# A change to a kernel

A Trainium2 kernel in raw Bass. Each change is traced through the code before it is run; then its result is given, and at the end why.

## The inputs

From the reference program:

~~~python
D_MODEL = 1024
BATCH = 1
SEQ = 256
DEPTH = 1
D_MIX = D_MODEL
HG_WIDTH = D_MIX // 2
HG_DK = 128
HG_DV = 128
HG_HEADS = HG_WIDTH // HG_DV
HG_CHUNK = 64
NSA_WIDTH = D_MIX - HG_WIDTH
NSA_DH = 64
NSA_HEADS = NSA_WIDTH // NSA_DH
NSA_KV_HEADS = 2
NSA_GROUP = NSA_HEADS // NSA_KV_HEADS
CMP_LEN = 32
CMP_STRIDE = 16
SLC_LEN = 64
SLC_TOPK = 16
WIN = 512
Q_BLOCK = 128
PLE_DIM = 256
PEER_HEADS = 8
PEER_NKEYS = 128
PEER_N = PEER_NKEYS * PEER_NKEYS
PEER_DKEY = 256
PEER_TOPK = 16
PEER_TOKEN_BLOCK = 128
EPS = 1e-6
KV_WIDTH = NSA_KV_HEADS * NSA_DH
SPLIT_SIZES = (HG_WIDTH, HG_WIDTH, HG_WIDTH, HG_WIDTH, NSA_WIDTH,
               KV_WIDTH, KV_WIDTH, KV_WIDTH, KV_WIDTH, KV_WIDTH, KV_WIDTH, 3 * NSA_HEADS)
SPLIT_POINTS = tuple(int(v) for v in np.cumsum(SPLIT_SIZES)[:-1])
D_IN = int(sum(SPLIT_SIZES))
DEPTH_2 = 2
SB_HEADS = 8
SB_HEAD_DIM = 64
SB_WIDTH = SB_HEADS * SB_HEAD_DIM
RET_HEADS = 4
RET_HEAD_DIM = 128
RET_WIDTH = RET_HEADS * RET_HEAD_DIM
def setup_inputs(seed=0):
    out = dict(first_inputs(seed))
    for name, value in second_inputs(seed + 1).items():
        if name != "x":
            out[name + "_2"] = value
    return out
def setup_inputs(seed=0):
    import zlib
    import numpy as np
    out = dict(_drawn_inputs(seed))
    spreads = {}
    factors = {'hg_lb_logits': 4.315,
     'hg_out_norm': 3.004,
     'nsa_q_norm': 2.741,
     'nsa_k_norm': 2.976,
     'ple_gate_norm': 8.0,
     'sb_q_gain_2': 8.0,
     'sb_k_gain_2': 8.0,
     'ret_out_gain_2': 7.243,
     'gla_b_alpha_2': 3.708,
     'gla_out_gain_2': 7.808,
     'ffn_norm_g_2': 3.412,
     'ffn_conv_b_2': 8.0}
    for name, (base, spread) in spreads.items():
        noise = np.random.default_rng([zlib.crc32(name.encode()), seed]).standard_normal(out[name].shape)
        drawn = base * np.exp(spread * noise) if base else spread * noise
        out[name] = __import__('jax').numpy.asarray(drawn.astype(out[name].dtype))
    for name, factor in factors.items():
        out[name] = (out[name] * factor).astype(out[name].dtype)
    return out
~~~

## The kernel

This version passes the check below. Parts that the changes do not touch are left out, as marked.

~~~python
from contextlib import ExitStack
import numpy as np
import concourse.bass as bass
from concourse import mybir
F32 = mybir.dt.float32
U32 = mybir.dt.uint32
I32 = mybir.dt.int32
ALU = mybir.AluOpType
ACT = mybir.ActivationFunctionType
X = mybir.AxisListType.X
P = 128
T, D = 256, 1024
TT, KD = T // P, D // P
EPS = 1e-6
BIG = 1e30
CH = 64
NCH = T // CH
HH, DK = 4, 128
HG_DV, GLA_DV = 128, 256
NH, NG, DH = 8, 2, 64
CMP_LEN, CMP_STRIDE = 32, 16
NCMP = (T - CMP_LEN) // CMP_STRIDE + 1
PH, NK, TOPK = 8, 128, 16
PAIRS = PH * TOPK
GATHER_SLOTS = 8
GBODY = 2 * TOPK
DFF = 2816
FT = DFF // P
FCH = FT // 2
HQ, HF, HI, HGT, NQ, NKC, NVC, NKS, NVS, NKW, NVW, NGATE, D_IN1 = (
    0, 512, 1024, 1536, 2048, 2560, 2688, 2816, 2944, 3072, 3200, 3328, 3352)
RING = 3
G_MIX, G_OUT1, G_PLE, G_MIX2, G_FFN2 = 0, 8, 16, (24, 40), (32, 48)
G_OUT2, G_OUT3, G_SBQ, G_SBK, G_NQ, G_KC, G_KS, G_KW, G_LB, G_BAL = 56, 64, 72, 73, 74, 75, 76, 77, 78, 86
G_ROWS, G_ONE = 90, 56
CW_ROWS = 4 * FT
C_COLS = {}
_at = 0
for _name, _n in (("ident", P), ("dist", TT * T), ("cbias", TT * NH * NCMP), ("cmask", TT * NCMP),
                  ("cos", TT * 64), ("sin", TT * 64), ("decay", HH * T), ("negstrict", P), ("negones", P),
                  ("sbmask", P), ("causal", CH), ("sel", NH * NCMP), ("blk", NH), ("iota", TOPK)):
    C_COLS[_name] = (_at, _at + _n)
    _at += _n
C_WIDTH = _at
SIDE = (0, 384)
SLOPES = [2.0 ** (-8.0 * (i + 1) / NH) for i in range(NH)]
def shape_constants():
    c = np.zeros((P, C_WIDTH), np.float32)
    def put(name, a):
        lo, hi = C_COLS[name]
        c[:a.shape[0], lo:hi] = a.reshape(a.shape[0], -1)
# ... lines 52 to 75 left out
    put("iota", np.tile(np.arange(TOPK, dtype=np.float32), (P, 1)))
    return c
def weight_chunks():
    out = [("w_in", c) for c in range(7)] + [("w_out", c) for c in range(2)]
    out += [("peer_wq", c) for c in range(4)] + [("ple_proj", 0)] + [("ple_gate_w", c) for c in range(2)]
    out += [("even_w_in", c) for c in range(7)] + [("even_w_out", c) for c in range(2)]
    out += [("up0", c) for c in range(FCH)] + [("down0", c) for c in range(FCH)]
    out += [("odd_w_in", c) for c in range(7)] + [("odd_w_out", c) for c in range(2)]
    out += [("up1", c) for c in range(FCH)] + [("down1", c) for c in range(FCH)]
    return out
CHUNKS = weight_chunks()
CHUNK_AT = {}
for _i, (_n, _c) in enumerate(CHUNKS):
    CHUNK_AT.setdefault(_n, _i)
def bank_plan():
    used, plan, turn = [0, 0], [], 0
    for name, c in CHUNKS:
        if name.startswith("down") or name == "ple_proj":
            plan.append((None, tuple(used)))
            if c == FCH - 1 or name == "ple_proj":
                used = [used[0] + 1, used[1] + 1]
        else:
            plan.append((turn, tuple(used)))
            used[turn] += 1
            turn = 1 - turn
    return plan
PLAN = bank_plan()
ROOTS = ["mix1", "nsa_qk", "hg", "kc", "nsa_o", "peer", "ple", "mix2a", "sbqk", "ret", "ffn2a", "mix2b", "gla", "ffn2b"]
TURNS = ["mix1", "out1", "peer", "ple", "mix2a", "out2", "ffn2a", "mix2b", "out3", "ffn2b"]
TURN_GAIN = {"mix1": G_MIX, "out1": G_OUT1, "peer": None, "ple": G_PLE, "mix2a": G_MIX2[0], "out2": G_OUT2,
             "ffn2a": G_FFN2[0], "mix2b": G_MIX2[1], "out3": G_OUT3, "ffn2b": G_FFN2[1]}
NORMS = ["mix1", "peer", "ple", "mix2a", "ffn2a", "mix2b", "ffn2b"]
N_ROW_DMAS = 39
def two_blocks(nc, a, consts, out):
    with ExitStack() as ctx:
        def sb(name, shape, dt=F32):
            return ctx.enter_context(nc.sbuf_tensor(name, shape, dt))
        def sem(name):
            return ctx.enter_context(nc.semaphore(name))
# ... lines 115 to 126 left out
        cst = sb("cst", [P, C_WIDTH])
        gcol = sb("gcol", [P, 96])
        cw = sb("cw", [P, 2, CW_ROWS])
        pe_col = sb("pe_col", [P, 2, CMP_LEN])
# ... lines 131 to 152 left out
        ps = ctx.enter_context(nc.psum_tensor("ps", [P, 8, 512], F32))
        psf = ps[:].rearrange("p b n -> p (b n)")
        ident = cst[:, slice(*C_COLS["ident"])]
        def cview(name):
            return cst[:, slice(*C_COLS[name])]
        def block(i, n=1):
            return arena[:, i:i + n, :].rearrange("p a n -> p (a n)")
        def grid(ap, b, c):
            return ap.rearrange("p (b c) -> p b c", b=b, c=c)
        def tokens(lo, n, tt=None):
            v = proj[:].rearrange("p (t n) -> p t n", t=TT)
            return v[:, :, lo:lo + n] if tt is None else v[:, tt, lo:lo + n]
        def pair(turn):
            return psf[:, turn * 1024:(turn + 1) * 1024]
        gbc = block(7)
        vblock = state[0:NH * NCMP, 0, 512:1024].rearrange("p (h d) -> p h d", h=NH)
        pc = state[:, 1, 512:512 + TT * NH * NCMP].rearrange("p (t n) -> p t n", t=TT)
        pcT = state[0:NH * NCMP, 2, 512:512 + TT * P].rearrange("p (t n) -> p t n", t=TT)
        p_raw, pT = grid(proj[:, 6144:6656], TT, T), grid(proj[:, 6656:7168], 2, T)
        rows = mixed[:].rearrange("p a n -> p (a n)")
        g_rows, cw_rows, pe_rows = rows[:, 0:P], grid(rows[:, P:3 * P], 2, P), grid(rows[:, 3 * P:5 * P], 2, P)
        w1 = wX[:].rearrange("p (k l m) -> p k l m", k=2, l=CMP_LEN)
        keys_raw, keysT = grid(wX[:, 0:2048], 16, P), grid(wX[:, 2048:4096], 16, P)
        ple = grid(wX[:, 0:2048], TT, D)
        gain_in, consts_in, x_in, rows_blank, rows_in, w1_in, small_in, keys_in, p_in = map(sem, (
            "gain_in", "consts_in", "x_in", "rows_blank", "rows_in", "w1_in", "small_in", "keys_in", "p_in"))
        chunk_loaded = [sem(f"chunk_loaded{i}") for i in range(RING)]
        chunk_done = sem("chunk_done")
        pair_read = [sem("pair_read0"), sem("pair_read1")]
        cols_turned, cols_ready = sem("cols_turned"), sem("cols_ready")
        h_ready, ss_ready, var_ready, std_ready = map(sem, ("h_ready", "ss_ready", "var_ready", "std_ready"))
        src_ready, turn_done, xT_ready = map(sem, ("src_ready", "turn_done", "xT_ready"))
# ... lines 185 to 188 left out
        cl_a_done, cl_a_ready, cl_k2_turned, cl_k2_ready = map(sem, (
            "cl_a_done", "cl_a_ready", "cl_k2_turned", "cl_k2_ready"))
# ... lines 191 to 215 left out
        for layer in range(2):
            weights[f"up{layer}"] = a["ffn_w_up_2"][layer].rearrange("(k p) (u n) -> p k u n", p=P, u=2)
            weights[f"down{layer}"] = a["ffn_w_down_2"][layer].rearrange("(k p) n -> p k n", p=P)
        def chunk_width(name, c):
            return min(512, weights[name].shape[2] - 512 * c)
        def slot(i):
            return ring[:, i % RING, :]
        def product_slot(i):
            name, c = CHUNKS[i]
            n = chunk_width(name, c)
            return slot(i)[:, 0:KD * n].rearrange("p (k n) -> p k n", k=KD)
        def read_out(i, side=None):
            turn_, used = PLAN[i]
            if turn_ is None:
                turn_ = side
            return pair_read[turn_], used[turn_] + 1
        def after(name):
            return {"mix1": (x_in, 16), "peer": read_out(CHUNK_AT["w_out"] + 1), "ple": (h_ready, 1),
                    "mix2a": (h_ready, 2), "ffn2a": read_out(CHUNK_AT["even_w_out"] + 1),
                    "mix2b": read_out(CHUNK_AT["down0"] + FCH - 1, 1),
                    "ffn2b": read_out(CHUNK_AT["odd_w_out"] + 1),
                    "end": read_out(CHUNK_AT["down1"] + FCH - 1, 1)}[name]
        blockctx = ctx.enter_context(nc.Block())
        @blockctx.sync
        def _(sp):
            sp.dma_start(h[:], a["x"][0].rearrange("(t p) d -> p t d", p=P)).then_inc(x_in, 16)
            for i, (name, c) in enumerate(CHUNKS):
                if i >= RING:
                    sp.wait_ge(chunk_done, i - RING + 1)
                if name == "ple_proj":
                    dst, src = slot(i)[:, 0:2048].rearrange("p (k n) -> p k n", k=2), a["ple_proj"][0].rearrange("(k p) n -> p k n", p=P)
                    sp.dma_start(dst, src).then_inc(chunk_loaded[i % RING], 16)
                elif name.startswith("up"):
                    dst = slot(i).rearrange("p (u k n) -> p u k n", u=2, k=KD)
                    sp.dma_start(dst, weights[name][:, :, :, 256 * c:256 * c + 256].rearrange("p k u n -> p u k n")).then_inc(chunk_loaded[i % RING], 16)
                elif name.startswith("down"):
                    dst = slot(i)[:, 0:2048].rearrange("p (k n) -> p k n", k=2)
                    sp.dma_start(dst, weights[name][:, 2 * c:2 * c + 2, :]).then_inc(chunk_loaded[i % RING], 16)
                else:
                    n = chunk_width(name, c)
                    sp.dma_start(product_slot(i), weights[name][:, :, 512 * c:512 * c + n]).then_inc(chunk_loaded[i % RING], 16)
            sp.wait_ge(*after("end"))
            sp.dma_start(out[0].rearrange("(t p) d -> p t d", p=P), h[:]).then_inc(out_stored, 16)
            sp.wait_ge(out_stored, 16)
        @blockctx.tensor
        def _(pe):
            mm = nc.tensor.matmul
            def turn(name):
                n = TURNS.index(name)
                src = mixed if name.startswith("out") else hn
                pe.wait_ge(src_ready, n + 1)
                for b in range(4):
                    for k in (2 * b, 2 * b + 1):
                        for tt in range(TT):
                            last = nc.tensor.transpose(ps[:, 4 + b, (k % 2) * T + tt * P:(k % 2) * T + (tt + 1) * P],
                                                       src[:, tt, k * P:(k + 1) * P], ident)
                    last.then_inc(turn_done, 1)
                pe.wait_ge(xT_ready, 4 * (n + 1))
            def begin(i):
                turn_, used = PLAN[i]
                pe.wait_ge(chunk_loaded[i % RING], 16 * (i // RING + 1))
                for side in (0, 1):
                    if turn_ in (None, side) and used[side]:
                        pe.wait_ge(pair_read[side], used[side])
            def by_tokens(i, lo, n, col0):
                w = product_slot(i)
                for tt in range(TT):
                    o = psf[:, 1024 * PLAN[i][0] + 512 * tt + col0:][:, 0:n]
                    for k in range(KD):
                        last = mm(o, xT[:, k, tt * P:(tt + 1) * P], w[:, k, lo:lo + n], start=(k == 0), stop=(k == KD - 1))
                return last
            def by_features(i, tiles, m=P):
                w = product_slot(i)
                for j in range(tiles):
                    o = psf[0:m, 1024 * PLAN[i][0] + T * j:][:, 0:T]
                    for k in range(KD):
                        last = mm(o, w[:, k, j * P:j * P + m], xT[:, k, :], start=(k == 0), stop=(k == KD - 1))
                return last
            def chunked_linear(n, dv, q1, k1, q2, k2, value, add_banks, o_banks):
                pe.wait_ge(cl_ready, n + 1)
                for hd in range(HH):
                    for tt in range(TT):
                        for cc in range(2):
                            at = slice(tt * P + cc * CH, tt * P + cc * CH + CH)
                            last = mm(ps[CH * cc:CH * cc + CH, 4, (hd * TT + tt) * CH:(hd * TT + tt + 1) * CH],
                                      k1[:, hd, at], q1[:, hd, at], start=True, stop=True, skip_group_check=True)
                last.then_inc(cl_a_done, 1)
                for tt in range(TT):
                    for hd in range(HH):
                        last = nc.tensor.transpose(ps[:, 5 + tt, hd * P:(hd + 1) * P], k2[:, hd, tt * P:(tt + 1) * P], ident)
                    last.then_inc(cl_k2_turned, 1)
                pe.wait_ge(cl_a_ready, n + 1)
                for c in range(NCH - 1):
                    tt, cc = c // 2, c % 2
                    pe.wait_ge(cl_k2_ready, 2 * n + tt + 1)
                    if c == 2:
                        pe.wait_ge(cl_state_ready, 3 * n + 1)
                    if c == 1:
                        pe.wait_ge(cl_k2_ready, 2 * n + 2)
                    for hd in range(HH):
                        o = psf[:, 512 * add_banks[c][hd * dv // 512] + hd * dv % 512:][:, 0:dv]
                        last = mm(o, k2tok[CH * cc:CH * cc + CH, tt, hd * DK:(hd + 1) * DK],
                                  value(tt, hd)[CH * cc:CH * cc + CH, :], start=True, stop=True)
                    last.then_inc(cl_add_done, 1)
                for tt in range(TT):
                    for hd in range(HH):
                        o = psf[:, 512 * o_banks[tt][hd * dv // 512] + hd * dv % 512:][:, 0:dv]
                        last = mm(o, aTm[:, hd * TT + tt, :], value(tt, hd), start=True, stop=False, skip_group_check=True)
                        for cc in range(2):
                            c = 2 * tt + cc
                            if c:
                                pe.wait_ge(cl_state_ready, 3 * n + c)
                                last = mm(o[CH * cc:CH * cc + CH, :], q2[:, hd, c * CH:(c + 1) * CH],
                                          state[:, c - 1, hd * dv:(hd + 1) * dv], start=False, stop=True, skip_group_check=True)
                    last.then_inc(cl_o_done, 1)
            def head_turns(n, src, count, bank0):
                for j in range(count):
                    for tt in range(TT):
                        last = nc.tensor.transpose(ps[:, bank0 + j // 2, (j % 2) * T + tt * P:(j % 2) * T + (tt + 1) * P],
                                                   src(j, tt), ident)
                    if j % 2:
                        last.then_inc(qk_turned, 1)
            pe.wait_ge(consts_in, 16)
            pe.wait_ge(rows_in, 16 * N_ROW_DMAS)
            nc.tensor.transpose(ps[:, 0, 0:G_ROWS], g_rows[0:G_ROWS, :], ident[0:G_ROWS, 0:G_ROWS])
            for layer in range(2):
                nc.tensor.transpose(ps[:, 0, 128 + 128 * layer:128 + 128 * layer + CW_ROWS],
                                    cw_rows[0:CW_ROWS, layer, :], ident[0:CW_ROWS, 0:CW_ROWS])
            for kind in range(2):
                last = nc.tensor.transpose(ps[:, 1, CMP_LEN * kind:CMP_LEN * (kind + 1)],
                                           pe_rows[0:CMP_LEN, kind, :], ident[0:CMP_LEN, 0:CMP_LEN])
            last.then_inc(cols_turned, 1)
            pe.wait_ge(cols_ready, 1)
            turn("mix1")
            i0 = CHUNK_AT["w_in"]
            for c in range(7):
                begin(i0 + c)
                if c < 2:
# ... lines 354 to 358 left out
                        o = psf[:, 1024 * PLAN[i0 + c][0] + 512 + T * tt:][:, 0:T]
                        for k in range(KD):
                            last = mm(o, xT[:, k, tt * P:(tt + 1) * P], w[:, k, T:2 * T], start=(k == 0), stop=(k == KD - 1))
                else:
                    last = by_tokens(i0 + c, 0, chunk_width("w_in", c), 0)
                last.then_inc(chunk_done, 1)
            for side in (0, 1):
                pe.wait_ge(pair_read[side], PLAN[i0 + 7][1][side])
            chunked_linear(0, HG_DV, grid(block(6), HH, T), grid(block(7), HH, T), grid(block(3), HH, T), grid(block(1), HH, T),
                           lambda tt, hd: tokens(HI + hd * HG_DV, HG_DV, tt), [[7], [0], [1]], [[2], [3]])
            kd = block(0).rearrange("p (t a g d) -> p t a g d", t=TT, a=2, g=NG)
            pe.wait_ge(qk_ready, 1)
            pe.wait_ge(cl_state_ready, 3)
            head_turns(0, lambda j, tt: tokens(NQ + j * P, P, tt) if j < 4 else kd[:, tt, (j - 4) // 2, (j - 4) % 2, :], 8, 4)
            pe.wait_ge(blk_ready, 1)
            pe.wait_ge(w1_in, 64)
            blkT = block(7)[:, 0:2 * CMP_LEN * NCMP].rearrange("p (k l n) -> p k l n", k=2, l=CMP_LEN)
            for kind in range(2):
# ... lines 377 to 382 left out
            pe.wait_ge(hid_ready, 1)
            pe.wait_ge(small_in, 32)
            for kind in range(2):
                for g in range(NG):
# ... lines 387 to 398 left out
            def half(hd):
                return slice(DH * (hd % 2), DH * (hd % 2) + DH)
# ... lines 401 to 405 left out
            def scores(u):
                tt, hd = u // NH, u % NH
                nk = (tt + 1) * P
                if u >= 2:
                    pe.wait_ge(s_shift, u - 1)
                for kind in range(2):
                    last = mm(ps[:, 4 + u % 2, kind * T:kind * T + nk], qT[half(hd), hd // 2, tt * P:(tt + 1) * P],
                              kT[half(hd), kind, hd // (NH // NG), 0:nk], start=True, stop=True)
                last.then_inc(s_done, 1)
# ... lines 415 to 449 left out
            def plain_product(name, n):
                i1 = CHUNK_AT[name]
                for c in range(n):
                    begin(i1 + c)
                    by_tokens(i1 + c, 0, 512, 0).then_inc(chunk_done, 1)
            turn("out1")
            pe.wait_ge(o_read, 2)
            plain_product("w_out", 2)
            pe.wait_ge(keys_in, 16)
            for hc in range(2 * PH):
                last = nc.tensor.transpose(psf[:, 2048 + hc * P:2048 + (hc + 1) * P], keys_raw[:, hc, :], ident)
# ... lines 461 to 470 left out
            for tt in range(TT):
# ... lines 472 to 475 left out
                last.then_inc(sk_done, 1)
            pe.wait_ge(p_in, 16)
            i1 = CHUNK_AT["ple_proj"]
            begin(i1)
# ... lines 480 to 507 left out
            def sticks(u):
                at = slice(DH * (u % 2), DH * (u % 2) + DH)
                mm(ps[:, 4 + u % 2, 0:T], skT[at, u // 2, 0:P], sqT[at, u // 2, :], start=True, stop=True)
                mm(ps[:, 4 + u % 2, T:T + P], skT[at, u // 2, P:T], sqT[at, u // 2, P:T], start=True, stop=True).then_inc(sb_z, 1)
# ... lines 512 to 552 left out
            plain_product("even_w_out", 2)
            def conv_ffn(layer):
                turn("ffn2" + "ab"[layer])
                i1 = CHUNK_AT[f"up{layer}"]
                for c in range(FCH):
                    begin(i1 + c)
                    w = slot(i1 + c).rearrange("p (u k n) -> p u k n", u=2, k=KD)
                    for u in range(2):
                        for f in range(2):
                            o = psf[:, 1024 * PLAN[i1 + c][0] + 512 * u + T * f:][:, 0:T]
                            for k in range(KD):
                                last = mm(o, w[:, u, k, f * P:(f + 1) * P], xT[:, k, :], start=(k == 0), stop=(k == KD - 1))
                    last.then_inc(chunk_done, 1)
                i1 = CHUNK_AT[f"down{layer}"]
                gT = grid(proj[:, 0:FT * T], FT, T)
                for c in range(FCH):
                    begin(i1 + c)
                    pe.wait_ge(*read_out(CHUNK_AT[f"up{layer}"] + c))
                    w = slot(i1 + c)[:, 0:2048].rearrange("p (k n) -> p k n", k=2)
                    for tt in range(TT):
                        for half_ in range(2):
                            for k in range(2):
                                last = mm(ps[:, 2 * tt + half_, :], gT[:, 2 * c + k, tt * P:(tt + 1) * P], w[:, k, 512 * half_:512 * half_ + 512],
                                          start=(c == 0 and k == 0), stop=(c == FCH - 1 and k == 1), skip_group_check=True)
                    last.then_inc(chunk_done, 1)
# ... lines 578 to 589 left out
            for side in (0, 1):
                pe.wait_ge(pair_read[side], PLAN[i1 + 7][1][side])
            pe.wait_ge(small_in, 32)
            for hd in range(HH):
                last = mm(psf[:, 4 * 512 + T * hd:][:, 0:T], walpha[:, hd * DK:(hd + 1) * DK], gaT[:], start=True, stop=True)
# ... lines 595 to 602 left out
            conv_ffn(1)
        @blockctx.scalar
        def _(act):
            do = nc.scalar.activation
            def squares(name):
                n = NORMS.index(name)
                act.wait_ge(*after(name))
                for tt in range(TT):
                    last = do(hn[:, tt, :], h[:, tt, :], ACT.Square, accum_out=ss[:, 2 * n + tt:2 * n + tt + 1])
                last.then_inc(ss_ready, 1)
            def root(name, w, p=P):
                k = ROOTS.index(name)
                act.wait_ge(var_ready, k + 1)
                do(std[0:p, k, 0:w], var[0:p, k, 0:w], ACT.Sqrt).then_inc(std_ready, 1)
            def turn(name):
                n, g = TURNS.index(name), TURN_GAIN[name]
                for b in (2, 3):
                    act.wait_ge(turn_done, 4 * n + b + 1)
                    for k in (2 * b, 2 * b + 1):
                        col = G_ONE if g is None else g + k
                        last = do(xT[:, k, :], ps[:, 4 + b, (k % 2) * T:(k % 2 + 1) * T], ACT.Copy, scale=gcol[:, col:col + 1])
                    last.then_inc(xT_ready, 1)
            def chunk(i):
                act.wait_ge(chunk_done, i + 1)
                return pair(PLAN[i][0]).rearrange("p (t n) -> p t n", t=TT)
            def copy_tokens(i, col, n=512):
                src = chunk(i)
                do(tokens(col, n), src[:, :, 0:n], ACT.Copy).then_inc(pair_read[PLAN[i][0]], 1)
            def decays(n):
                act.wait_ge(cl_diff, 2 * n + 1)
                if n == 0:
                    do(block(6), block(5), ACT.Exp)
                    do(block(7), block(5), ACT.Exp, scale=-1.0)
                else:
                    do(block(7), block(4), ACT.Exp, scale=-1.0)
                do(block(3), block(4), ACT.Exp)
                do(dec[:, n, :], grid(block(4), HH * NCH, CH)[:, :, CH - 1], ACT.Exp).then_inc(cl_exp, 1)
            def last_decay(n):
                act.wait_ge(cl_diff, 2 * n + 2)
                do(block(1), block(5), ACT.Exp).then_inc(cl_exp, 1)
            def keys_to_tokens(n):
                for tt in range(TT):
                    act.wait_ge(cl_k2_turned, 2 * n + tt + 1)
                    do(k2tok[:, tt, :], ps[:, 5 + tt, :], ACT.Copy).then_inc(cl_k2_ready, 1)
            squares("mix1")
            root("mix1", TT)
            turn("mix1")
            act.wait_ge(lb_in, 1)
            do(lbw[:, 1:3, :], lbw[:, 1:3, :], ACT.Exp).then_inc(lb_exp, 1)
            i0 = CHUNK_AT["w_in"]
            act.wait_ge(chunk_done, i0 + 1)
# ... lines 654 to 673 left out
            for b, g in enumerate((G_NQ, G_NQ, G_KS, G_KW)):
                act.wait_ge(qk_turned, b + 1)
                dst = block(2)[:, 512 * b:512 * b + 512] if b < 2 else block(6)[:, 512 * (b - 2):512 * (b - 1)]
                do(dst, ps[:, 4 + b, :], ACT.Copy, scale=gcol[:, g:g + 1]).then_inc(qk_read, 1)
            act.wait_ge(hid_done, 1)
            for g in range(NG):
# ... lines 680 to 684 left out
            def exps(u):
                tt, hd = u // NH, u % NH
                nk = (tt + 1) * P
                act.wait_ge(s_shift, u + 1)
                for kind in range(2):
                    e = block(0)[:, (u % 2) * 512 + kind * T:][:, 0:nk]
                    last = do(e, e, ACT.Exp, bias=nmx[:, u, kind:kind + 1], accum_out=sums[:, tt, kind, hd:hd + 1])
                last.then_inc(s_exp, 1)
# ... lines 693 to 715 left out
            do(pT.rearrange("p k t -> p (k t)"), ps[:, 0, :], ACT.Copy).then_inc(pleT_ready, 1)
            act.wait_ge(chunk_done, CHUNK_AT["ple_proj"] + 1)
            for side in (0, 1):
                do(ple[:, side, :], pair(side), ACT.Copy).then_inc(pair_read[side], 1)
            for tt in range(TT):
                act.wait_ge(rows_used, GATHER_SLOTS + PAIRS * (tt + 1))
# ... lines 722 to 738 left out
            for b, g in enumerate((G_SBQ, G_SBQ, G_SBK, G_SBK)):
                act.wait_ge(qk_turned, 4 + b + 1)
                do(block(b // 2)[:, 512 * (b % 2):512 * (b % 2) + 512], ps[:, 4 + b, :], ACT.Copy,
                   scale=gcol[:, g:g + 1]).then_inc(qk_read, 1)
            for b in range(4):
                act.wait_ge(qk_turned, 8 + b + 1)
                do(block(2, 2)[:, 512 * b:512 * b + 512], ps[:, b, :], ACT.Copy).then_inc(qk_read, 1)
            W = T + P
# ... lines 747 to 769 left out
            turn("out2")
            def conv_ffn(layer):
                name = "ffn2" + "ab"[layer]
                squares(name)
                root(name, TT)
                turn(name)
                for c in range(FCH):
                    act.wait_ge(conv_ready, layer * FCH + c + 1)
                    e = block(c % 2)[:, 0:512]
                    do(e, e, ACT.Silu).then_inc(conv_silu, 1)
# ... lines 780 to 811 left out
        def _(dve):
            v = nc.vector
            links = [0]
            def link(ins):
                links[0] += 1
                ins.then_inc(dve_chain, 1)
                dve.wait_ge(dve_chain, links[0])
            def rsqrt(name, src, w, p=P, width=None):
                k = ROOTS.index(name)
                v.tensor_scalar(var[0:p, k, 0:w], src, 1.0 / width, EPS, ALU.mult, ALU.add).then_inc(var_ready, 1)
                dve.wait_ge(std_ready, k + 1)
                link(v.reciprocal(rstd[0:p, k, 0:w], std[0:p, k, 0:w]))
                return rstd[0:p, k, 0:w]
            def norm(name, gain=None):
                n = NORMS.index(name)
                dve.wait_ge(ss_ready, n + 1)
                r = rsqrt(name, ss[:, 2 * n:2 * n + 2], TT, width=D)
                for tt in range(TT):
                    ins = v.tensor_scalar(hn[:, tt, :], h[:, tt, :], r[:, tt:tt + 1], None, ALU.mult)
                    if tt and gain is None:
                        ins.then_inc(src_ready, 1)
                    elif tt:
                        link(ins)
                if gain is not None:
                    dve.wait_ge(gain_in, 16)
                    v.tensor_tensor(hn[:], hn[:], gain.unsqueeze(1).broadcast_to((P, TT, D)), ALU.mult).then_inc(src_ready, 1)
            def turn(name):
                n, g = TURNS.index(name), TURN_GAIN[name]
                for b in (0, 1):
                    dve.wait_ge(turn_done, 4 * n + b + 1)
                    for k in (2 * b, 2 * b + 1):
                        col = G_ONE if g is None else g + k
                        ins = v.tensor_scalar(xT[:, k, :], ps[:, 4 + b, (k % 2) * T:(k % 2 + 1) * T], gcol[:, col:col + 1], None, ALU.mult)
                    ins.then_inc(xT_ready, 1)
            def residual(name, n=2):
                i1 = CHUNK_AT[name]
                for c in range(n):
                    dve.wait_ge(chunk_done, i1 + c + 1)
                    o = h[:, :, 512 * c:512 * (c + 1)]
                    v.tensor_tensor(o, o, pair(PLAN[i1 + c][0]).rearrange("p (t n) -> p t n", t=TT), ALU.add)\
                        .then_inc(pair_read[PLAN[i1 + c][0]], 1)
            def over(ap, shape):
                return ap.unsqueeze(len(shape) - 1).broadcast_to(shape)
# ... lines 855 to 873 left out
            def chunk_states(n, dv, add_banks):
                dve.wait_ge(cl_a_done, n + 1)
                for cc in range(2):
                    part = slice(CH * cc, CH * cc + CH)
                    mask = cview("causal").bitcast(I32)[part].unsqueeze(1).broadcast_to((CH, HH * TT, CH))
                    ins = v.copy_predicated(aTm[part, :, part], mask, grid(ps[part, 4, :], HH * TT, CH))
                ins.then_inc(cl_a_ready, 1)
                for c in range(NCH - 1):
                    dve.wait_ge(cl_add_done, 3 * n + c + 1)
                    for hd in range(HH):
                        new = psf[:, 512 * add_banks[c][hd * dv // 512] + hd * dv % 512:][:, 0:dv]
                        o = state[:, c, hd * dv:(hd + 1) * dv]
                        if c == 0:
                            ins = v.tensor_copy(o, new)
                        else:
                            ins = v.scalar_tensor_tensor(o, state[:, c - 1, hd * dv:(hd + 1) * dv], dec[:, n, hd * NCH + c:hd * NCH + c + 1],
                                                         new, ALU.mult, ALU.add)
                    ins.then_inc(cl_state_ready, 1)
                    dve.wait_ge(cl_state_ready, 3 * n + c + 1)
            def heads_rms(name, x, sq, n, w):
                link(v.tensor_tensor(sq, x, x, ALU.mult))
                k = ROOTS.index(name)
                link(v.tensor_reduce(std[:, k, 0:n], grid(sq, n, w), X, ALU.add))
                return rsqrt(name, std[:, k, 0:n], n, width=w)
            v.memset(aTm[:], 0.0)
            link(v.memset(reset[:], 1.0))
            v.memset(grid(reset[:], HH * NCH, CH)[:, :, 0], 0.0)
            dve.wait_ge(cols_turned, 1)
            link(v.tensor_copy(gcol[:, 0:G_ROWS], ps[:, 0, 0:G_ROWS]))
            for col in (G_SBQ, G_NQ):
                v.tensor_scalar(gcol[:, col:col + 1], gcol[:, col:col + 1], DH ** -0.5, None, ALU.mult)
            v.tensor_copy(cw[:], grid(ps[:, 0, 128:384], 2, 128)[:, :, 0:CW_ROWS])
            v.tensor_copy(pe_col[:], grid(ps[:, 1, 0:2 * CMP_LEN], 2, CMP_LEN)).then_inc(cols_ready, 1)
            dve.wait_ge(cols_ready, 1)
            norm("mix1")
            l0, l1 = gcol[:, G_LB:G_LB + HH], gcol[:, G_LB + HH:G_LB + 2 * HH]
            link(v.tensor_tensor(lbw[:, 0, :], l0, l1, ALU.max))
            v.tensor_tensor(lbw[:, 1, :], l0, lbw[:, 0, :], ALU.subtract)
            v.tensor_tensor(lbw[:, 2, :], l1, lbw[:, 0, :], ALU.subtract).then_inc(lb_in, 1)
# ... lines 913 to 929 left out
            v.tensor_scalar(block(2), block(1), -1.0, 1.0, ALU.mult, ALU.add)
            chunk_decays(0)
            dve.wait_ge(sig_ready, 3)
            gate = tokens(HGT, 512)
            src = pair(PLAN[i0 + 3][0]).rearrange("p (t n) -> p t n", t=TT)
            v.tensor_tensor(gate, src, gate, ALU.mult).then_inc(pair_read[PLAN[i0 + 3][0]], 1)
            chunk_states(0, HG_DV, [[7], [0], [1]])
            dve.wait_ge(*read_out(i0 + 6))
            dve.wait_ge(*read_out(i0 + 5))
            dve.wait_ge(*read_out(i0 + 4))
            k = ROOTS.index("nsa_qk")
            sq = block(4, 2)[:, 0:TT * 768].rearrange("p (t n) -> p t n", t=TT)
            for lo, n, at in ((NQ, 512, 0), (NKS, 128, 512), (NKW, 128, 640)):
# ... lines 943 to 1012 left out
            def shift(u):
                tt, hd = u // NH, u % NH
                nk = (tt + 1) * P
                dve.wait_ge(s_done, u + 1)
                s_ = grid(block(0)[:, (u % 2) * 512:(u % 2 + 1) * 512], 2, T)[:, :, 0:nk]
                d_ = grid(cview("dist"), TT, T)[:, tt, 0:nk].unsqueeze(1).broadcast_to((P, 2, nk))
                link(v.scalar_tensor_tensor(s_, d_, -SLOPES[hd], grid(ps[:, 4 + u % 2, :], 2, T)[:, :, 0:nk], ALU.mult, ALU.add))
                v.tensor_reduce(nmx[:, u, :], s_, X, ALU.max, negate=True).then_inc(s_shift, 1)
# ... lines 1021 to 1149 left out
            dve.wait_ge(*read_out(i1))
            dve.wait_ge(*read_out(i1 + 1))
            k = ROOTS.index("sbqk")
            for tt in range(TT):
# ... lines 1154 to 1160 left out
            ins.then_inc(qk_ready, 1)
            dve.wait_ge(*read_out(i1 + 3))
            dve.wait_ge(*read_out(i1 + 4))
            shape = (P, 2 * HH, 64)
            for tt in range(TT):
# ... lines 1166 to 1180 left out
            W = T + P
            def diagonal(ap):
                return grid(ap, 3, P)[:, 0:3:2, :]
# ... lines 1184 to 1221 left out
            residual("even_w_out")
            def conv_ffn(layer):
                name = "ffn2" + "ab"[layer]
                norm(name)
                turn(name)
                i1 = CHUNK_AT[f"up{layer}"]
                gT = grid(proj[:, 0:FT * T], FT, T)
                for c in range(FCH):
                    dve.wait_ge(chunk_done, i1 + c + 1)
                    u_, v_ = (grid(pair(PLAN[i1 + c][0])[:, 512 * j:512 * j + 512], 2, T) for j in range(2))
                    e = grid(block(c % 2)[:, 0:512], 2, T)
                    def tap(j, f):
                        return cw[:, layer, j * FT + 2 * c + f:j * FT + 2 * c + f + 1]
                    for f in range(2):
                        ins = v.tensor_scalar(e[:, f, :], u_[:, f, :], tap(2, f), tap(3, f), ALU.mult, ALU.add)
                    link(ins)
                    for back in (1, 2):
                        for f in range(2):
                            ins = v.scalar_tensor_tensor(e[:, f, back:T], u_[:, f, 0:T - back], tap(2 - back, f), e[:, f, back:T], ALU.mult, ALU.add)
                        if back == 1:
                            link(ins)
                    ins.then_inc(conv_ready, 1)
                    dve.wait_ge(conv_silu, layer * FCH + c + 1)
                    v.tensor_tensor(gT[:, 2 * c:2 * c + 2, :], e, v_, ALU.mult).then_inc(pair_read[PLAN[i1 + c][0]], 1)
                i1 = CHUNK_AT[f"down{layer}"]
                dve.wait_ge(chunk_done, i1 + FCH)
                for tt in range(TT):
                    v.tensor_tensor(h[:, tt, :], h[:, tt, :], pair(tt), ALU.add).then_inc(pair_read[tt], 1)
# ... lines 1250 to 1276 left out
            v.tensor_tensor(mixed[:], grid(block(4, 2), TT, 1024), tokens(2048, 1024), ALU.mult).then_inc(src_ready, 1)
            turn("out3")
            residual("odd_w_out")
            conv_ffn(1)
        @blockctx.gpsimd
        def _(pool):
            pool.dma_start(cst[:], consts).then_inc(consts_in, 16)
            pool.memset(rows[:, 0:5 * P], 1.0).then_inc(rows_blank, 1)
            pool.wait_ge(rows_blank, 1)
            def to_rows(dst, src):
                pool.dma_start(dst, src).then_inc(rows_in, 16)
            n_rows = 0
            lines = [(G_MIX, 8, a["mix_norm"][0]), (G_OUT1, 4, a["hg_out_norm"][0]), (G_OUT1 + 4, 4, a["nsa_out_norm"][0]),
                     (G_PLE, 8, a["ple_gate_norm"][0]), (G_MIX2[0], 8, a["mix_norm_g_2"][0]), (G_MIX2[1], 8, a["mix_norm_g_2"][1]),
                     (G_FFN2[0], 8, a["ffn_norm_g_2"][0]), (G_FFN2[1], 8, a["ffn_norm_g_2"][1]),
                     (G_LB, 4, a["hg_lb_logits"][0]), (G_LB + 4, 4, a["hg_lb_logits"][1]), (G_BAL, 4, a["gla_b_alpha_2"][0])]
            lines += [(G_OUT2 + 4 + j, 1, a["ret_out_gain_2"][0]) for j in range(HH)]
            lines += [(G_OUT3 + 2 * j, 2, a["gla_out_gain_2"][0]) for j in range(HH)]
            for row, n, src in lines:
                to_rows(g_rows[row:row + n, :], src.rearrange("(r c) -> r c", c=P))
                n_rows += 1
            for row, src in ((G_SBQ, a["sb_q_gain_2"][0]), (G_SBK, a["sb_k_gain_2"][0]), (G_NQ, a["nsa_q_norm"][0]),
                             (G_KC, a["nsa_k_norm"][0, 0]), (G_KS, a["nsa_k_norm"][0, 1]), (G_KW, a["nsa_k_norm"][0, 2])):
                for half_ in range(2):
                    to_rows(g_rows[row:row + 1, DH * half_:DH * half_ + DH], src.rearrange("(r c) -> r c", r=1))
                    n_rows += 1
            for layer in range(2):
                to_rows(cw_rows[0:3 * FT, layer, :], a["ffn_conv_w_2"][layer].rearrange("j (f c) -> (j f) c", c=P))
                to_rows(cw_rows[3 * FT:4 * FT, layer, :], a["ffn_conv_b_2"][layer].rearrange("(f c) -> f c", c=P))
                n_rows += 2
            for kind in range(2):
                for half_ in range(2):
                    to_rows(pe_rows[0:CMP_LEN, kind, DH * half_:DH * half_ + DH], a["cmp_pe"][0, kind])
                    n_rows += 1
            assert n_rows == N_ROW_DMAS
            for half_ in range(2):
                for kind in range(2):
                    pool.dma_start(w1[DH * half_:DH * half_ + DH, kind], a["cmp_w1"][0, kind].rearrange("(l d) m -> d l m", d=DH)).then_inc(w1_in, 16)
            pool.dma_start(w2[:], a["cmp_w2"][0].rearrange("k d m -> d k m")).then_inc(small_in, 16)
            pool.dma_start(walpha[:], a["gla_w_alpha_2"][0]).then_inc(small_in, 16)
            pool.wait_ge(hid_done, 1)
            pool.dma_start(keys_raw, a["peer_keys"][0].rearrange("h c k d -> k (h c) d")).then_inc(keys_in, 16)
            pool.dma_start(gbc, a["ffn_norm"][0].partition_broadcast(P)).then_inc(gain_in, 16)
            pool.wait_ge(src_ready, 2)
            pool.dma_start(p_raw, a["p"][0, 0].rearrange("(t p) d -> p t d", p=P)).then_inc(p_in, 16)
            for side, tt in ((0, 0), (0, 1), (1, 0), (1, 1)):
                table = a["peer_u" if side == 0 else "peer_v"][0]
                base = PAIRS * (2 * side + tt)
                if side == 0:
                    pool.wait_ge(idx_ready, tt + 1)
                with pool.Fori(0, PAIRS // GBODY) as i:
                    for half_ in range(GBODY // TOPK):
                        pool.tensor_copy(stage[:, half_, :], routes[:, tt, bass.ds(i * GBODY + half_ * TOPK, TOPK)]).then_inc(pool_chain, 1)
                        pool.wait_ge(pool_chain, i * 2 + (2 * (PAIRS // GBODY) * (2 * side + tt) + half_ + 1))
                        for k in range(TOPK):
                            b = half_ * TOPK + k
                            pool.wait_ge(rows_used, i * GBODY + (base + b + 1))
                            pool.sem_inc(slots_taken, 1)
                            pool.indirect_dma_start(arena[:, b % GATHER_SLOTS, :], None, table,
                                                    bass.IndirectOffsetOnAxis(ap=stage[:, half_, k:k + 1], axis=0))\
                                .then_inc(gathered[b % GATHER_SLOTS], 16)
def kernel(**inputs):
# ... lines 1339 to 1342 left out
    for name, value in inputs.items():
        value = np.ascontiguousarray(value)
        arrays["in_" + name] = value
        aps[name] = nc.dram_tensor("in_" + name, value.shape, mybir.dt.from_np(value.dtype), kind="ExternalInput").ap()
    arrays["shape_constants"] = shape_constants()
    consts = nc.dram_tensor("shape_constants", (P, C_WIDTH), F32, kind="ExternalInput").ap()
    out = nc.dram_tensor("out", (1, T, D), F32, kind="ExternalOutput").ap()
# ... lines 1350 to 1353 left out
~~~

## The check

Each version is built for the chip and then run in the instruction-level simulator with its race detector on. The run must end, and the outputs must be finite and agree with the reference within bounds. A version can fail by a data race, a semaphore race, a deadlock, NaN or inf, wrong values, a read of memory that it has not written, or a refusal by the build. The simulator fills memory that was never written with NaN and refuses most reads of bytes that still belong to an earlier tile.

## Change 1, to the kernel above

~~~diff
--- before.py
+++ after.py
@@ -30,9 +30,10 @@
 HQ, HF, HI, HGT, NQ, NKC, NVC, NKS, NVS, NKW, NVW, NGATE, D_IN1 = (
     0, 512, 1024, 1536, 2048, 2560, 2688, 2816, 2944, 3072, 3200, 3328, 3352)
 RING = 3
-G_MIX, G_OUT1, G_PLE, G_MIX2, G_FFN2 = 0, 8, 16, (24, 40), (32, 48)
-G_OUT2, G_OUT3, G_SBQ, G_SBK, G_NQ, G_KC, G_KS, G_KW, G_LB, G_BAL = 56, 64, 72, 73, 74, 75, 76, 77, 78, 86
-G_ROWS, G_ONE = 90, 56
+G_MIX, G_LB, FIRST_ROWS = 0, 8, 16
+G_OUT1, G_PLE, G_MIX2, G_FFN2, G_OUT2, G_OUT3 = 16, 24, (32, 40), (48, 56), 64, 72
+G_SBQ, G_SBK, G_NQ, G_KC, G_KS, G_KW, G_BAL, G_COLS = 80, 81, 82, 83, 84, 85, 86, 90
+G_ROWS, G_ONE = G_COLS - FIRST_ROWS, G_OUT2
 CW_ROWS = 4 * FT
 C_COLS = {}
 _at = 0
@@ -105,7 +106,7 @@
 TURN_GAIN = {"mix1": G_MIX, "out1": G_OUT1, "peer": None, "ple": G_PLE, "mix2a": G_MIX2[0], "out2": G_OUT2,
              "ffn2a": G_FFN2[0], "mix2b": G_MIX2[1], "out3": G_OUT3, "ffn2b": G_FFN2[1]}
 NORMS = ["mix1", "peer", "ple", "mix2a", "ffn2a", "mix2b", "ffn2b"]
-N_ROW_DMAS = 39
+N_ROW_DMAS = 24
 def two_blocks(nc, a, consts, out):
     with ExitStack() as ctx:
         def sb(name, shape, dt=F32):
@@ -171,11 +172,13 @@
         p_raw, pT = grid(proj[:, 6144:6656], TT, T), grid(proj[:, 6656:7168], 2, T)
         rows = mixed[:].rearrange("p a n -> p (a n)")
         g_rows, cw_rows, pe_rows = rows[:, 0:P], grid(rows[:, P:3 * P], 2, P), grid(rows[:, 3 * P:5 * P], 2, P)
+        first_rows = rows[0:FIRST_ROWS, 5 * P:6 * P]
         w1 = wX[:].rearrange("p (k l m) -> p k l m", k=2, l=CMP_LEN)
         keys_raw, keysT = grid(wX[:, 0:2048], 16, P), grid(wX[:, 2048:4096], 16, P)
         ple = grid(wX[:, 0:2048], TT, D)
-        gain_in, consts_in, x_in, rows_blank, rows_in, w1_in, small_in, keys_in, p_in = map(sem, (
-            "gain_in", "consts_in", "x_in", "rows_blank", "rows_in", "w1_in", "small_in", "keys_in", "p_in"))
+        gain_in, ident_in, consts_in, first_in, rows_blank, rows_in, w1_in, small_in, keys_in, p_in = map(sem, (
+            "gain_in", "ident_in", "consts_in", "first_in", "rows_blank", "rows_in", "w1_in", "small_in", "keys_in", "p_in"))
+        x_in = [sem(f"x_in{tt}") for tt in range(TT)]
         chunk_loaded = [sem(f"chunk_loaded{i}") for i in range(RING)]
         chunk_done = sem("chunk_done")
         pair_read = [sem("pair_read0"), sem("pair_read1")]
@@ -230,7 +233,7 @@
                 turn_ = side
             return pair_read[turn_], used[turn_] + 1
         def after(name):
-            return {"mix1": (x_in, 16), "peer": read_out(CHUNK_AT["w_out"] + 1), "ple": (h_ready, 1),
+            return {"peer": read_out(CHUNK_AT["w_out"] + 1), "ple": (h_ready, 1),
                     "mix2a": (h_ready, 2), "ffn2a": read_out(CHUNK_AT["even_w_out"] + 1),
                     "mix2b": read_out(CHUNK_AT["down0"] + FCH - 1, 1),
                     "ffn2b": read_out(CHUNK_AT["odd_w_out"] + 1),
@@ -238,7 +241,8 @@
         blockctx = ctx.enter_context(nc.Block())
         @blockctx.sync
         def _(sp):
-            sp.dma_start(h[:], a["x"][0].rearrange("(t p) d -> p t d", p=P)).then_inc(x_in, 16)
+            for tt in range(TT):
+                sp.dma_start(h[:, tt, :], a["x"][0, tt * P:(tt + 1) * P, :]).then_inc(x_in[tt], 16)
             for i, (name, c) in enumerate(CHUNKS):
                 if i >= RING:
                     sp.wait_ge(chunk_done, i - RING + 1)
@@ -335,16 +339,9 @@
                                                    src(j, tt), ident)
                     if j % 2:
                         last.then_inc(qk_turned, 1)
-            pe.wait_ge(consts_in, 16)
-            pe.wait_ge(rows_in, 16 * N_ROW_DMAS)
-            nc.tensor.transpose(ps[:, 0, 0:G_ROWS], g_rows[0:G_ROWS, :], ident[0:G_ROWS, 0:G_ROWS])
-            for layer in range(2):
-                nc.tensor.transpose(ps[:, 0, 128 + 128 * layer:128 + 128 * layer + CW_ROWS],
-                                    cw_rows[0:CW_ROWS, layer, :], ident[0:CW_ROWS, 0:CW_ROWS])
-            for kind in range(2):
-                last = nc.tensor.transpose(ps[:, 1, CMP_LEN * kind:CMP_LEN * (kind + 1)],
-                                           pe_rows[0:CMP_LEN, kind, :], ident[0:CMP_LEN, 0:CMP_LEN])
-            last.then_inc(cols_turned, 1)
+            pe.wait_ge(ident_in, 16)
+            pe.wait_ge(first_in, 32)
+            nc.tensor.transpose(ps[:, 0, 0:FIRST_ROWS], first_rows, ident[0:FIRST_ROWS, 0:FIRST_ROWS]).then_inc(cols_turned, 1)
             pe.wait_ge(cols_ready, 1)
             turn("mix1")
             i0 = CHUNK_AT["w_in"]
@@ -362,6 +359,17 @@
                 else:
                     last = by_tokens(i0 + c, 0, chunk_width("w_in", c), 0)
                 last.then_inc(chunk_done, 1)
+                if c == 2:
+                    pe.wait_ge(rows_in, 16 * N_ROW_DMAS)
+                    nc.tensor.transpose(ps[:, 4, 0:G_ROWS], g_rows[0:G_ROWS, :], ident[0:G_ROWS, 0:G_ROWS])
+                    for layer in range(2):
+                        nc.tensor.transpose(ps[:, 4, 128 + 128 * layer:128 + 128 * layer + CW_ROWS],
+                                            cw_rows[0:CW_ROWS, layer, :], ident[0:CW_ROWS, 0:CW_ROWS])
+                    for kind in range(2):
+                        last = nc.tensor.transpose(ps[:, 5, CMP_LEN * kind:CMP_LEN * (kind + 1)],
+                                                   pe_rows[0:CMP_LEN, kind, :], ident[0:CMP_LEN, 0:CMP_LEN])
+                    last.then_inc(cols_turned, 1)
+            pe.wait_ge(cols_ready, 2)
             for side in (0, 1):
                 pe.wait_ge(pair_read[side], PLAN[i0 + 7][1][side])
             chunked_linear(0, HG_DV, grid(block(6), HH, T), grid(block(7), HH, T), grid(block(3), HH, T), grid(block(1), HH, T),
@@ -606,8 +614,11 @@
             do = nc.scalar.activation
             def squares(name):
                 n = NORMS.index(name)
-                act.wait_ge(*after(name))
+                if name != "mix1":
+                    act.wait_ge(*after(name))
                 for tt in range(TT):
+                    if name == "mix1":
+                        act.wait_ge(x_in[tt], 16)
                     last = do(hn[:, tt, :], h[:, tt, :], ACT.Square, accum_out=ss[:, 2 * n + tt:2 * n + tt + 1])
                 last.then_inc(ss_ready, 1)
             def root(name, w, p=P):
@@ -644,6 +655,11 @@
                 for tt in range(TT):
                     act.wait_ge(cl_k2_turned, 2 * n + tt + 1)
                     do(k2tok[:, tt, :], ps[:, 5 + tt, :], ACT.Copy).then_inc(cl_k2_ready, 1)
+            lo, hi = C_COLS["ident"]
+            act.dma_start(cst[:, lo:hi], consts[:, lo:hi]).then_inc(ident_in, 16)
+            act.dma_start(first_rows[G_MIX:G_MIX + KD, :], a["mix_norm"][0].rearrange("(r c) -> r c", c=P)).then_inc(first_in, 16)
+            act.dma_start(first_rows[G_LB:G_LB + 2 * HH, :], a["hg_lb_logits"].rearrange("l (r c) -> (l r) c", c=P)).then_inc(first_in, 16)
+            act.dma_start(cst[:, hi:C_WIDTH], consts[:, hi:C_WIDTH]).then_inc(consts_in, 16)
             squares("mix1")
             root("mix1", TT)
             turn("mix1")
@@ -899,11 +915,7 @@
             link(v.memset(reset[:], 1.0))
             v.memset(grid(reset[:], HH * NCH, CH)[:, :, 0], 0.0)
             dve.wait_ge(cols_turned, 1)
-            link(v.tensor_copy(gcol[:, 0:G_ROWS], ps[:, 0, 0:G_ROWS]))
-            for col in (G_SBQ, G_NQ):
-                v.tensor_scalar(gcol[:, col:col + 1], gcol[:, col:col + 1], DH ** -0.5, None, ALU.mult)
-            v.tensor_copy(cw[:], grid(ps[:, 0, 128:384], 2, 128)[:, :, 0:CW_ROWS])
-            v.tensor_copy(pe_col[:], grid(ps[:, 1, 0:2 * CMP_LEN], 2, CMP_LEN)).then_inc(cols_ready, 1)
+            v.tensor_copy(gcol[:, 0:FIRST_ROWS], ps[:, 0, 0:FIRST_ROWS]).then_inc(cols_ready, 1)
             dve.wait_ge(cols_ready, 1)
             norm("mix1")
             l0, l1 = gcol[:, G_LB:G_LB + HH], gcol[:, G_LB + HH:G_LB + 2 * HH]
@@ -933,6 +945,14 @@
             gate = tokens(HGT, 512)
             src = pair(PLAN[i0 + 3][0]).rearrange("p (t n) -> p t n", t=TT)
             v.tensor_tensor(gate, src, gate, ALU.mult).then_inc(pair_read[PLAN[i0 + 3][0]], 1)
+            dve.wait_ge(consts_in, 16)
+            dve.wait_ge(cols_turned, 2)
+            link(v.tensor_copy(gcol[:, FIRST_ROWS:G_COLS], ps[:, 4, 0:G_ROWS]))
+            for col in (G_SBQ, G_NQ):
+                v.tensor_scalar(gcol[:, col:col + 1], gcol[:, col:col + 1], DH ** -0.5, None, ALU.mult)
+            v.tensor_copy(cw[:], grid(ps[:, 4, 128:384], 2, 128)[:, :, 0:CW_ROWS])
+            v.tensor_copy(pe_col[:], grid(ps[:, 5, 0:2 * CMP_LEN], 2, CMP_LEN)).then_inc(cols_ready, 1)
+            dve.wait_ge(cols_ready, 2)
             chunk_states(0, HG_DV, [[7], [0], [1]])
             dve.wait_ge(*read_out(i0 + 6))
             dve.wait_ge(*read_out(i0 + 5))
@@ -1280,34 +1300,32 @@
             conv_ffn(1)
         @blockctx.gpsimd
         def _(pool):
-            pool.dma_start(cst[:], consts).then_inc(consts_in, 16)
             pool.memset(rows[:, 0:5 * P], 1.0).then_inc(rows_blank, 1)
             pool.wait_ge(rows_blank, 1)
+            n_rows = 0
             def to_rows(dst, src):
+                nonlocal n_rows
                 pool.dma_start(dst, src).then_inc(rows_in, 16)
-            n_rows = 0
-            lines = [(G_MIX, 8, a["mix_norm"][0]), (G_OUT1, 4, a["hg_out_norm"][0]), (G_OUT1 + 4, 4, a["nsa_out_norm"][0]),
-                     (G_PLE, 8, a["ple_gate_norm"][0]), (G_MIX2[0], 8, a["mix_norm_g_2"][0]), (G_MIX2[1], 8, a["mix_norm_g_2"][1]),
-                     (G_FFN2[0], 8, a["ffn_norm_g_2"][0]), (G_FFN2[1], 8, a["ffn_norm_g_2"][1]),
-                     (G_LB, 4, a["hg_lb_logits"][0]), (G_LB + 4, 4, a["hg_lb_logits"][1]), (G_BAL, 4, a["gla_b_alpha_2"][0])]
-            lines += [(G_OUT2 + 4 + j, 1, a["ret_out_gain_2"][0]) for j in range(HH)]
-            lines += [(G_OUT3 + 2 * j, 2, a["gla_out_gain_2"][0]) for j in range(HH)]
-            for row, n, src in lines:
-                to_rows(g_rows[row:row + n, :], src.rearrange("(r c) -> r c", c=P))
                 n_rows += 1
-            for row, src in ((G_SBQ, a["sb_q_gain_2"][0]), (G_SBK, a["sb_k_gain_2"][0]), (G_NQ, a["nsa_q_norm"][0]),
-                             (G_KC, a["nsa_k_norm"][0, 0]), (G_KS, a["nsa_k_norm"][0, 1]), (G_KW, a["nsa_k_norm"][0, 2])):
+            def lines(col, n, src):
+                to_rows(g_rows[col - FIRST_ROWS:col - FIRST_ROWS + n, :], src)
+            for col, n, src in ((G_OUT1, 4, a["hg_out_norm"][0]), (G_OUT1 + 4, 4, a["nsa_out_norm"][0]),
+                                (G_PLE, KD, a["ple_gate_norm"][0]), (G_BAL, HH, a["gla_b_alpha_2"][0])):
+                lines(col, n, src.rearrange("(r c) -> r c", c=P))
+            for col, src in ((G_MIX2[0], a["mix_norm_g_2"]), (G_FFN2[0], a["ffn_norm_g_2"])):
+                lines(col, 2 * KD, src.rearrange("l (r c) -> (l r) c", c=P))
+            lines(G_OUT2 + HH, HH, a["ret_out_gain_2"][0].partition_broadcast(HH))
+            for j in range(HH):
+                lines(G_OUT3 + 2 * j, 2, a["gla_out_gain_2"][0].rearrange("(r c) -> r c", c=P))
+            for col, n, src in ((G_SBQ, 1, a["sb_q_gain_2"]), (G_SBK, 1, a["sb_k_gain_2"]), (G_NQ, 1, a["nsa_q_norm"]),
+                                (G_KC, 3, a["nsa_k_norm"][0])):
                 for half_ in range(2):
-                    to_rows(g_rows[row:row + 1, DH * half_:DH * half_ + DH], src.rearrange("(r c) -> r c", r=1))
-                    n_rows += 1
+                    to_rows(g_rows[col - FIRST_ROWS:col - FIRST_ROWS + n, DH * half_:DH * half_ + DH], src)
             for layer in range(2):
                 to_rows(cw_rows[0:3 * FT, layer, :], a["ffn_conv_w_2"][layer].rearrange("j (f c) -> (j f) c", c=P))
-                to_rows(cw_rows[3 * FT:4 * FT, layer, :], a["ffn_conv_b_2"][layer].rearrange("(f c) -> f c", c=P))
-                n_rows += 2
-            for kind in range(2):
-                for half_ in range(2):
-                    to_rows(pe_rows[0:CMP_LEN, kind, DH * half_:DH * half_ + DH], a["cmp_pe"][0, kind])
-                    n_rows += 1
+            to_rows(cw_rows[3 * FT:4 * FT, :, :], a["ffn_conv_b_2"].rearrange("l (f c) -> f l c", c=P))
+            for half_ in range(2):
+                to_rows(pe_rows[0:CMP_LEN, :, DH * half_:DH * half_ + DH], a["cmp_pe"][0].rearrange("k l d -> l k d"))
             assert n_rows == N_ROW_DMAS
             for half_ in range(2):
                 for kind in range(2):
~~~

### Trace

1. Hunks in order.
- Constants: gain columns renumbered. `G_MIX`=0 and `G_LB`=8 form a first group of 16; the rest occupy 16..89, with `G_ROWS`=74 and `G_ONE`=64.
- `N_ROW_DMAS` goes from 39 to 24.
- New view `first_rows` = `rows[0:16, 640:768]`; new semaphores `ident_in`, `first_in`, and `x_in` as a list of two.
- `after` loses "mix1". SP loads `h` in two DMAs.
- PE: a 16-row transpose into bank 0 at the start. The other transposes move behind w_in chunk 2, into banks 4 and 5, followed by `cols_ready` 2 after the loop.
- ACT: `squares` waits per half. Four DMAs are issued from ACT: ident, two row groups, and the remaining constants.
- DVE: 16 columns copied early; the rest is copied before `chunk_states(0, ...)`, after waits on `consts_in` and `cols_turned` 2.
- Pool: the constants load is removed and the row DMAs are merged.

2. Column map. Does any group overlap? `G_OUT1` 16..23, `G_PLE` 24..31, `G_MIX2` 32..47, `G_FFN2` 48..63, `G_OUT2` 64..71, `G_OUT3` 72..79, then 80..85 singly, and `G_BAL` 86..89. Total is 90 = `G_COLS`. In `g_rows` these are rows 0..73, and `ps[:, 4, 0:74]` goes to `gcol[:, 16:90]`, which is 74 columns. `G_ONE`=64 is g_row 48. Rows 48..51 receive no DMA and keep the 1.0 of `pool.memset(rows[:, 0:5 * P], 1.0)`, while `ret_out_gain` fills 52..55. Both the unit column and the ungained half of out2 hold ones.

3. DMA count. `lines` gives 4 + 2 + 1 + 4 = 11. The four half-width sources times 2 give 8, making 19. Conv weights give 2, the merged conv bias 1, and cmp_pe 2: 24 in total. The assertion holds and `rows_in` reaches 384, as PE waits. `n_rows = 0` precedes `to_rows`, so `nonlocal` resolves.

4. Shapes of merged DMAs.
- `mix_norm_g_2` was indexed [0] and [1] with 8 rows each; `(l r) c` gives 16 x 128, layer 1 at 40 and 56, matching `G_MIX2[1]` and `G_FFN2[1]`.
- Bias: destination `cw_rows[66:88, :, :]` is 22 x 2 x 128, source `f l c` is 22 x 2 x 128.
- cmp_pe: destination 32 x 2 x 64, source `l k d` the same. Partitions are dim 0 of each destination, as the Trainium skill's DMA rules require.
- `nsa_k_norm[0]` is 3 x 64 onto columns 83..85, in the order KC, KS, KW.
- Is `sb_q_gain_2` one row? `gla_out_gain_2[0]` serves layer 1 and `ret_out_gain_2[0]` layer 0, so per-kind arrays are stacked by kind. That points to (1, 64) for sb gains; the shape itself is not printed.
- `hg_lb_logits`: both rows 0 and 1 were read, and the maximum is over two only, so 8 x 128 fits `first_rows[8:16]`.

5. `first_rows` bytes. Does the Pool memset clobber them? It covers columns 0..639 and `first_rows` starts at 640, so the unordered ACT DMAs and the Pool memset are disjoint. Both DMAs share `first_in`, but PE waits for 32, the full sum, so no partial-count ambiguity arises. The ident DMA has its own semaphore, waited at 16.

6. First transpose. Its input is 16 partitions by 128, identity 16 x 16, output `ps[:, 0, 0:16]`. DVE waits `cols_turned` 1, copies, increments `cols_ready`, then waits on it. `l0`/`l1` read 8..15, inside the copied 16. PE waits `cols_ready` 1 before w_in chunk 0 writes bank 0. The mix1 turn scales by columns 0..7 only. ACT reaches them after `turn_done`, which PE increments after `cols_ready` 1, so ACT is ordered too.

7. The `h` halves. ACT waits `x_in[0]` then `x_in[1]` before the matching Square. DVE's `norm` waits `ss_ready` 1, incremented by the tt=1 Square, which follows both waits in ACT's FIFO. Later readers of `h` come behind that. Each DMA has its own semaphore, so out-of-order completion cannot satisfy a wrong wait. No printed caller of `after` passes "mix1" any more.

8. Moved transposes and banks 4, 5. `turn("mix1")` leaves banks 4..7 read by DVE and ACT. PE's `pe.wait_ge(xT_ready, 4)` covers all four increments, so those reads are complete. The w_in products alternate between pairs 0 and 1, banks 0..3, which ACT and DVE read meanwhile: no bank shared. Spans in bank 4: 0..73, 128..215, 256..343, under 512. DVE reads the same spans through `128:384` cut to 88. Bank 5 holds 64 columns for `pe_col`. `chunked_linear` next writes bank 4, but only after `pe.wait_ge(cols_ready, 2)`, which DVE increments on its last PSUM copy. The earlier copies precede it in DVE's FIFO.

9. Is there a cycle? PE at c=2 waits for Pool DMAs, which wait only for `rows_blank`. Chunk 3 then runs; ACT's sigmoid and DVE's gate product need nothing from `cols_ready` 2. DVE waits `cols_turned` 2, already queued behind chunk 2. PE's chunk 5 needs the pair 1 read of chunk 3, which DVE does before its new waits. The final `cols_ready` 2 follows DVE's copies, which do not need `cl_a_done`. ACT's `consts_in` DMA is issued before its first wait. The order closes without a loop.

10. Constants beyond ident. Who reads them before `consts_in`? `cview("causal")` in `chunk_states` is behind `dve.wait_ge(consts_in, 16)`. PE reads only ident up to `cols_ready` 2, which carries the constants wait onward. The body of `chunk_decays` and the left-out DVE/ACT lines before this point are not shown; its printed companions use `reset` and the arena, and nothing printed places a constant read there.

11. Later columns, `cw`, `pe_col`. ACT's `G_NQ` scaling waits `qk_turned`, which PE gives after `cols_ready` 2. `link` separates the gcol copy from the in-place scaling of SBQ and NQ, and `dve.wait_ge(cols_ready, 2)` follows before DVE's own readers. Where blk adds `pe_col` is left out; `blk_ready` is consumed only after chunked_linear. DVE writes to columns 16..89 while earlier readers use 0..15: disjoint.

12. Lifetime of `mixed` as `rows`. It is now read until chunk 2. The printed consumers of `mixed` are the out turns, far later; outputs of hg require `cl_o_done`, which PE reaches after those transposes. A left-out early writer is not indicated.

13. Legality. ACT DMAs are plain fp32 copies, which the Trainium skill allows on the hardware descriptor path. Three more semaphores is small growth; the full total cannot be formed. `cst[:, hi:C_WIDTH]` is 128 contiguous rows, far from any descriptor limit.

14. Weighing: no printed line yields a fault. The riskiest new access is DVE reading banks 4/5 and constants late, closed by the waits on `consts_in` and `cols_turned` 2, with PE's `cols_ready` 2 guarding reuse. Residual risk lies in left-out early readers and unprinted array shapes. The forecast is a pass.

Verdict before the run: it passes the check (chance of passing: 88 in 100).

### Result

The version passed the check.

## Why change 1 passed

A near version failed with a data race:

~~~text
RaceCondition: Single-core race (core 0)
READ(cst) without proper synchronization with prior op WRITE(cst) that updates consts_in to 16, but this READ only waited on consts_in >= 0. The prior op is SDMA packets on HWDGE queue of Activation (qActDynamicHW) engines 0,1,2,3,4,5,6,7,8,9,10,11,12,13,14,15 (#3 on engine 0).
Prior Instruction I-2912 : ACT DMACopy out=[dt.float32@cst_set+128:[[2782, 128], [1, 2654]]] in=[dt.float32@shape_constants_set+128:[[2782, 128], [1, 2654]]] queue=qActDynamicHW mode=Copy oob_is_err=True cce_op=AluOpType.bypass single_packet=False ant_dge_precooked=True  update:S[consts_in]+=16
[cut]
~~~

From that version to this one:

~~~diff
--- before.py
+++ after.py
@@ -946,4 +946,5 @@
             src = pair(PLAN[i0 + 3][0]).rearrange("p (t n) -> p t n", t=TT)
             v.tensor_tensor(gate, src, gate, ALU.mult).then_inc(pair_read[PLAN[i0 + 3][0]], 1)
+            dve.wait_ge(consts_in, 16)
             dve.wait_ge(cols_turned, 2)
             link(v.tensor_copy(gcol[:, FIRST_ROWS:G_COLS], ps[:, 4, 0:G_ROWS]))
~~~

The weakest place is the late load of the non-identity constants. ACT issues `act.dma_start(cst[:, hi:C_WIDTH], consts[:, hi:C_WIDTH]).then_inc(consts_in, 16)`, and the first printed reader of those columns is DVE in `chunk_states`, through `cview("causal")`.

Of the loads of constants and gain rows, PE waits only on `ident_in`, `first_in` and `rows_in` before it increments `cols_turned` to 2, so `cols_turned` 2 says nothing about this DMA. `dve.wait_ge(consts_in, 16)` alone supplies the order. PE and ACT then inherit it where they wait on what DVE increments afterwards, such as `cols_ready` 2.

The near version lacks exactly that line. Its message names the DMA write at offset 128, 2654 columns wide (2782 less 128), and a read of `cst` that "only waited on consts_in >= 0". The reader is cut from the message; likely it is the `copy_predicated` with the causal mask.

In the original kernel one DMA brought all of `cst`. PE waited `consts_in` 16 before the transposes, and DVE inherited that through `cols_turned` 1.

The deciding rule, that data has landed only once the completion semaphore has its full increment, is in the Trainium skill's page on DMA, and the message enforces it. On a chip the near version could read stale mask words if the DMA were late; not run.

The trace in hindsight. The forecast was right. Step 10 decided it: it asked "Who reads them before `consts_in`?" and closed `cview("causal")` with the wait whose absence fails the near version. The recounts hold: 24 row DMAs and 384 on `rows_in`, 74 rows into columns 16..89, three more semaphores. Step 4 inferred the shape of `sb_q_gain_2`. Steps 10, 11 and 12 rested partly on left-out lines: the body of `chunk_decays`, the place where `pe_col` is read, and early writers of `mixed`. The pass settles those doubts for the simulator only.

To carry over. When one constants load is split so that an early semaphore covers only a part, find the first reader of the remaining part on each engine and check that it waits, directly or through another engine, for that part's own DMA to reach its full count.
